# Hybrid transformer block: differential attention, mLSTM branch and gated feed-forward

A Trainium2 kernel in raw Bass, and a series of changes to it. Each change is traced through the code, then its result is given.

The kernel streams weights in numbered chunks: the sync queue loads each chunk into `w_raw`, ScalarE rounds it to `w_hi`, the vector engine forms the remainder in `w_lo`, and TensorE multiplies both parts into PSUM banks `acc`, and for the down projection into `aux` as well. Chunks 0 to 95 are the input projections in twelve groups of eight, chunks 96 to 127 the output projection, and the feed-forward chunks follow. Beside each chunk up to 127, ScalarE and the vector engine each run `small_work(n)`, which holds the norms, gates, softmax attention and mLSTM steps at fixed values of `n`, many of them given by the `AT_` constants and `LAG`; these steps work through the `aux` banks and shared SBUF buffers such as `stage`, `scaled` and `gated`. The engines are ordered only by counting semaphores: `hi_done`, `lo_done` and `chunk_used` pace the weight ring, and further semaphores order the hand-overs of the small work.

## The inputs

The reference program's inputs, by name, type and shape:

~~~text
x: float32 [1, 256, 2048]
norm1_w: float32 [1, 2048]
w_in: float32 [1, 2048, 6152]
conv_w: float32 [1, 4, 1024]
conv_b: float32 [1, 1024]
i_bias: float32 [1, 4]
f_bias: float32 [1, 4]
m_norm_w: float32 [1, 4, 256]
q_norm_w: float32 [1, 128]
k_norm_w: float32 [1, 128]
lambda_q1: float32 [1, 128]
lambda_k1: float32 [1, 128]
lambda_q2: float32 [1, 128]
lambda_k2: float32 [1, 128]
a_norm_w: float32 [1, 4, 256]
w_out: float32 [1, 2048, 2048]
norm2_w: float32 [1, 2048]
w_gate: float32 [1, 2048, 5632]
w_up: float32 [1, 2048, 5632]
w_down: float32 [1, 5632, 2048]
~~~

## The kernel

This version passes the check below. Parts that the changes do not touch are left out, as marked.

~~~python
import math
from contextlib import ExitStack
import numpy as np
import concourse.bass as bass
from concourse import mybir
F32 = mybir.dt.float32
F32R = mybir.dt.float32r
ALU = mybir.AluOpType
ACT = mybir.ActivationFunctionType
AX = mybir.AxisListType
P = 128
SEQ = 256
TT = SEQ // P
D = 2048
KT = D // P
D_FF = 5632
KF = D_FF // P
NG = 512
CH = 2 * NG
HEADS = 4
DQK = 128
DV = 256
CONV_W = 4
EPS = 1e-6
NEG = -1e30
LAM_INIT = 0.8 - 0.6 * math.exp(-0.3 * 0)
SCALE = DQK ** -0.5
RAW = 4
SPLIT = 4
C_MQK, C_MV, C_MO, C_IF = 0, 1024, 2048, 3072
C_AQ, C_AK, C_AV = 3080, 4104, 5128
G_AQ, G_AK, G_AV, G_MQ, G_MK, G_MV, G_MO = 0, 2, 4, 6, 7, 8, 10
IN_COLS = [C_AQ + NG * g for g in range(6)] + [NG * g for g in range(6)]
GC = KT // 2
IN_CHUNKS = len(IN_COLS) * GC
OUT0 = IN_CHUNKS
OUT_GROUPS = D // NG
FF0 = OUT0 + OUT_GROUPS * GC
FF_SLICES = D_FF // NG
FF_CHUNKS = 2 * GC
DOWN0 = FF0 + FF_SLICES * FF_CHUNKS
DOWN_CHUNKS = KF
R_N1, R_N2, R_MN, R_AN, R_CW, R_CB, R_QN, R_KN, R_LAM = 0, 16, 32, 40, 48, 80, 88, 89, 90
N_PAR = 94
AT_PAR, AT_GATES, AT_ROWS, AT_COLS = 5, 14, 18, 28
AT_SCORE = [39 + 5 * h for h in range(HEADS)]
AT_PT = [p + 4 for p in AT_SCORE]
AT_PV = [p + 5 for p in AT_SCORE]
AT_Y = [p + 7 for p in AT_SCORE]
AT_CONV = [GC * (G_MQ + 1) + 7, GC * (G_MK + 1) + 7]
AT_MS = [73 + 4 * h for h in range(HEADS)]
AT_MPV = [p + 4 for p in AT_MS]
AT_MY = [94, 99]
LAG = 3
def hybrid_block_kernel(nc, x, norm1_w, w_in, conv_w, conv_b, i_bias, f_bias, m_norm_w, q_norm_w,
# ... lines 56 to 58 left out
    with ctx:
        def sb(name, shape, dt=F32, stack=ctx, parts=P):
            return stack.enter_context(nc.sbuf_tensor(name, [parts] + shape, dt))
        def sem(name):
            return ctx.enter_context(nc.semaphore(name))
# ... lines 64 to 158 left out
        acc = [ctx.enter_context(nc.psum_tensor(f"acc{i}", [P, NG], F32)) for i in range(4)]
        aux = [ctx.enter_context(nc.psum_tensor(f"aux{i}", [P, NG], F32)) for i in range(4)]
# ... lines 161 to 244 left out
        def tiles(w):
            return w[0].rearrange("(k p) n -> p k n", p=P)
# ... lines 247 to 251 left out
        def _(sp):
            def load(n, src, slot, wait=True):
                if wait:
                    sp.wait_ge(lo_done, n - (RAW - 1))
                dst = w_raw[:, slot, :].rearrange("p (k n) -> p k n", k=src.shape[1])
                sp.dma_start(dst, src).then_inc(raw_landed[slot], 16)
# ... lines 258 to 263 left out
            with sp.Fori(1, OUT_GROUPS + 1) as g:
                for c in range(GC):
                    k = (2 * c + KT // 2) % KT
                    load(g * GC + (OUT0 - GC + c), wout_t[:, k:k + 2, bass.ds(g * NG - NG, NG)], c % RAW)
            with sp.Fori(1, FF_SLICES + 1) as i:
                for c in range(FF_CHUNKS):
# ... lines 270 to 313 left out
        CONSTS = 9
        @block.tensor
        def _(pe):
# ... lines 317 to 333 left out
            def turn(src, banks, done):
                for t in range(TT):
                    for b in range(4):
                        mm = pe.transpose(banks[t][:, P * b:P * (b + 1)], src[:, t, P * b:P * (b + 1)], ident[:])
                mm.then_inc(done, 1)
            def turn_x(b):
                pe.wait_ge(x_landed[b], 16)
                if b >= 2:
                    pe.wait_ge(turn_lo, 2 * (b - 1))
                turn(res[:, :, NG * b:NG * (b + 1)], aux[2 * (b % 2):2 * (b % 2) + 2], turned)
            def gates():
                pe.wait_ge(wif_lo, 1)
                pe.wait_ge(turn_lo, 8)
                for t in range(TT):
                    o = aux[2][:, 16 * t:16 * t + 16]
                    for k in range(KT):
                        a, b = act_hi[:, k, P * t:P * (t + 1)], act_lo[:, k, P * t:P * (t + 1)]
                        pe.matmul(o, a, w_if_parts[:, k, :], start=(k == 0), stop=False)
                        pe.matmul(o[:, 0:8], b, w_if_parts[:, k, 0:8], start=False, stop=(k == KT - 1))
                pe.matmul(aux[2][:, 32:34], ones[:], lam_prod, start=True, stop=True).then_inc(gates_done, 1)
            def gate_rows():
                pe.wait_ge(gates_read, 1)
                for j in range(2):
                    for t in range(TT):
                        mm = pe.transpose(aux[3][0:HEADS, SEQ * j + P * t:SEQ * j + P * (t + 1)],
                                          gate_cols[:, t, HEADS * j:HEADS * (j + 1)], ident[:])
                mm.then_inc(rows_turned, 1)
            def gate_columns():
                pe.wait_ge(rows_ready, 1)
                pe.wait_ge(lam_read, 1)
                for j, row in enumerate((a_row, neg_m)):
                    for t in range(TT):
                        o = 8 * j + 4 * t
                        mm = pe.transpose(aux[2][:, o:o + 4], row[:, P * t:P * (t + 1)], ident[0:4, 0:4])
                mm.then_inc(cols_turned, 1)
# ... lines 369 to 379 left out
            def turn_mat(h):
                pe.wait_ge(mat_ready, h + 1)
                if h:
                    pe.wait_ge(mat_out, h)
                for b in range(3):
                    mm = pe.transpose(aux[2][:, P * b:P * (b + 1)], a_mat[:, P * b:P * (b + 1)], ident[:])
                mm.then_inc(mat_turned, 1)
            def attend(h):
                pe.wait_ge(mat_out, h + 1)
                pe.wait_ge(av_ready, 2 * (h // 2 + 1))
                if h:
                    pe.wait_ge(y_mul, h)
                v = slice(DV * h, DV * (h + 1))
                pe.matmul(aux[3][:, 0:DV], a_turn[:, 0:P], av[:, 0, v], start=True, stop=True)
                pe.matmul(aux[3][:, DV:2 * DV], a_turn[:, P:2 * P], av[:, 0, v], start=True, stop=False)
                pe.matmul(aux[3][:, DV:2 * DV], a_turn[:, 2 * P:3 * P], av[:, 1, v],
                          start=False, stop=True).then_inc(pv_done, 1)
            def turn_y(h):
                pe.wait_ge(y_scaled, h + 1)
                for b in range(2):
                    for t in range(TT):
                        mm = pe.transpose(aux[3][:, SEQ * b + P * t:SEQ * b + P * (t + 1)],
                                          stage[:, t, P * b:P * (b + 1)], ident[:])
                mm.then_inc(y_turned, 1)
# ... lines 404 to 414 left out
            def lstm_scores(h):
                if h == 0:
                    pe.wait_ge(silu_done, 2)
                else:
                    pe.wait_ge(mw_ready, h)
                pe.matmul(aux[0][:, 0:SEQ], mk[:, h, 0:P], mq[:, h, :], start=True, stop=True)
                pe.matmul(aux[0][:, SEQ:SEQ + P], mk[:, h, P:SEQ], mq[:, h, P:SEQ], start=True, stop=True)
                pe.matmul(aux[1][:, 0:SEQ], select[:, h, :], neg_run[:], start=True,
                          stop=True).then_inc(m_scored, 1)
# ... lines 424 to 440 left out
            for n in range(IN_CHUNKS):
# ... lines 442 to 469 left out
                for h in range(HEADS):
                    if n == AT_SCORE[h]:
                        scores(h)
                    if n == AT_PT[h]:
                        turn_mat(h)
                    if n == AT_PV[h]:
                        attend(h)
                    if n == AT_Y[h]:
                        turn_y(h)
                    if n == AT_MS[h]:
                        lstm_scores(h)
                    if n == AT_MPV[h]:
                        lstm_attend(h)
                if g in (G_MQ + 1, G_MK + 1) and c == LAG:
                    turn_mqk(g - G_MQ - 1)
                if n == AT_MY[0]:
                    pe.wait_ge(stage_ready, 14)
                    turn(stage, aux[0:2], turned)
            for n in range(OUT0, FF0):
                g, c = divmod(n - OUT0, GC)
                if c == 0:
                    if g < 2:
# ... lines 492 to 500 left out
                chunk(n, n % SPLIT, [[b] for b in banks], (k, k + 1), 1, y_hi, y_lo, c == 0, c == GC - 1)
                if n == AT_MY[1]:
                    pe.wait_ge(stage_ready, 16)
                    pe.wait_ge(turn_lo, 10)
# ... lines 505 to 532 left out
            def turn_hidden(i):
                pe.wait_ge(hid_ready, i * 2)
                if isinstance(i, int):
                    pe.wait_ge(hid_lo_done, i * 2 - 2)
                else:
                    pe.wait_ge(hid_lo_done, i * 2 - 2 + 2 * 0)
                turn(stage, aux[0:2], hid_turned)
# ... lines 540 to 558 left out
        def _(act):
            steps = [0]
            def then(ins):
                steps[0] += 1
                ins.then_inc(act_step, 1)
                act.wait_ge(act_step, steps[0])
            def split_hi(n, slot):
                use = (n - slot) // RAW + 1 if isinstance(n, int) else None
                if use is not None:
                    act.wait_ge(raw_landed[slot], 16 * use)
                else:
                    raise NotImplementedError
                if n >= SPLIT:
                    act.wait_ge(chunk_used, n - (SPLIT - 1))
                act.activation(w_hi[:, slot, :], w_raw[:, slot, :], ACT.Copy).then_inc(hi_done, 1)
            def turned_hi(dst, j, wait, t):
                act.wait_ge(scaled_ready, j)
                act.activation(dst, scaled[:, t, :].rearrange("p (k s) -> p k s", k=4),
                               ACT.Copy).then_inc(turn_hi, 1)
            act.dma_start(par_rows[R_N1:R_N1 + KT, :], norm1_w[0].rearrange("(r c) -> r c", c=P)).then_inc(par_landed, 16)
            def x_hi(b):
                for t in range(TT):
                    turned_hi(act_hi[:, 4 * b:4 * b + 4, P * t:P * (t + 1)], 2 * b + t + 1, None, t)
            def x_squares(b):
                for t in range(TT):
                    if b:
                        act.wait_ge(x_squared, 2 * b - 1 + t)
                    act.activation(gated[:, t, :], res[:, t, NG * b:NG * (b + 1)], ACT.Square,
                                   accum_out=ss_x[:, t, b:b + 1]).then_inc(x_squared, 1)
            def par_copy(j):
                act.wait_ge(par_turned, j + 1)
                cols, src = [(slice(0, R_N2), acc[3]), (slice(R_N2, N_PAR), aux[0])][j]
                act.activation(par[:, cols], src[:, 0:cols.stop - cols.start], ACT.Copy).then_inc(par_ready, 1)
            def small_work(n):
                g, c = n // GC, n % GC
                if n in (1, 3, 5):
                    x_hi((n + 1) // 2)
                if n in (2, 4, 6, 7):
                    x_squares((2, 4, 6, 7).index(n))
                if n == 8:
                    act.wait_ge(x_tot, 1)
                    act.wait_ge(const_ready, CONSTS)
                    act.activation(root, tot, ACT.Sqrt, bias=eps, scale=1.0 / D).then_inc(x_root, 1)
                if n == 9:
                    par_copy(1)
                    act.wait_ge(wif_landed, 16)
                    act.activation(w_if_parts[:, :, 0:8], w_if[:], ACT.Copy).then_inc(wif_hi, 1)
                if 1 <= g <= 4 and c == LAG - 1:
                    act.wait_ge(chunk_used, g * GC)
                    banks = acc[2 * ((g - 1) % 2):2 * ((g - 1) % 2) + 2]
                    for t in range(TT):
                        act.activation(gated[:, t, :], banks[t][:], ACT.Square).then_inc(squared, 1)
                if 1 <= g <= 4 and c == LAG:
                    act.wait_ge(qk_var, g)
                    act.activation(qk_root, qk_v, ACT.Sqrt, bias=eps).then_inc(qk_rooted, 1)
                if 1 <= g <= 4 and c == 2 * LAG:
                    act.wait_ge(qk_turned, g)
                    dst, w = (aq, R_QN) if g <= 2 else (ak, R_KN)
                    b = 4 * ((g - 1) % 2)
                    for t in range(TT):
                        act.activation(dst[:, b:b + 4, P * t:P * (t + 1)],
                                       aux[t][:].rearrange("p (k s) -> p k s", k=4),
                                       ACT.Copy, scale=par[:, w:w + 1]).then_inc(qk_out, 1)
                if 5 <= g <= 10 and c == LAG - 1:
                    act.wait_ge(chunk_used, g * GC)
                    banks = acc[2 * ((g - 1) % 2):2 * ((g - 1) % 2) + 2]
                    for t in range(TT):
                        if g - 1 < G_MQ:
                            o = NG * (g - 1 - G_AV)
                            dst, src, done = av[:, t, o:o + NG], banks[t][:], av_ready
                        elif g - 1 < G_MV:
                            dst, src, done = stage[:, t, :], banks[t][:], stage_ready
                            act.wait_ge(y_turned, 3 if g - 1 == G_MQ else 4)
                        else:
                            o = 2 * (g - 1 - G_MV)
                            dst = mv[:, t, o:o + 2, 0:DV]
                            src, done = banks[t][:].rearrange("p (h d) -> p h d", h=2), mv_ready
                        act.activation(dst, src, ACT.Copy, scale=r1[:, t:t + 1]).then_inc(done, 1)
                if n == AT_GATES + LAG:
                    act.wait_ge(gates_read, 1)
                    act.activation(lam_exp, aux[2][:, 32:34], ACT.Exp).then_inc(lam_exped, 1)
                if n == AT_ROWS + LAG:
                    act.wait_ge(f_ready, 1)
                    then(act.activation(f_exp[:], f_abs[:], ACT.Exp, scale=-1.0))
                    act.activation(f_ln[:], f_exp[:], ACT.Ln, bias=one_col[0:HEADS, :]).then_inc(ln_ready, 1)
                if n == AT_COLS + LAG:
                    act.wait_ge(cols_read, 1)
                    act.activation(exp_nm, aux[2][:, 8:16], ACT.Exp).then_inc(cols_read, 1)
                for h in range(HEADS):
                    if n == AT_SCORE[h] + LAG + 1:
                        act.wait_ge(maxed, h + 1)
                        if h:
                            act.wait_ge(mat_ready, h)
                        for c in range(2):
                            act.activation(probs[:, c, 0:P], aux[1][:, P * c:P * (c + 1)], ACT.Exp,
                                           bias=a_nmax[:, c:c + 1], scale=SCALE, accum_out=a_sum[:, c:c + 1])
                            e = act.activation(probs[:, c, P:P + SEQ], aux[0][:, SEQ * c:SEQ * (c + 1)], ACT.Exp,
                                               bias=a_nmax[:, 2 + c:3 + c], scale=SCALE,
                                               accum_out=a_sum[:, 2 + c:3 + c])
                        e.then_inc(exped, 1)
                    if n == AT_PT[h] + 1:
                        act.wait_ge(mat_turned, h + 1)
                        if h:
                            act.wait_ge(pv_done, h)
                        act.activation(a_turn[:], aux[2][:, 0:P + SEQ], ACT.Copy).then_inc(mat_out, 1)
                    if n == AT_PV[h] + 2:
                        act.wait_ge(pv_done, h + 1)
                        for t in range(TT):
                            s = act.activation(gated[:, t, 0:DV], aux[3][:, DV * t:DV * (t + 1)], ACT.Square,
                                               accum_out=y_ss[:, t:t + 1])
                        then(s)
                        act.activation(y_root, y_ss, ACT.Sqrt, bias=eps, scale=1.0 / DV).then_inc(y_squared, 1)
                    if n == AT_Y[h] + LAG:
                        act.wait_ge(y_mul, h + 1)
                        act.activation(y_hi[:, 8 + 2 * h:10 + 2 * h, :],
                                       scaled[:, 0, :].rearrange("p (k s) -> p k s", k=2),
                                       ACT.Copy).then_inc(y_hi_done, 1)
                if g in (G_MQ + 1, G_MK + 1) and c == 2 * LAG:
                    j = g - G_MQ - 1
                    act.wait_ge(m_turned, j + 1)
                    if j:
                        act.wait_ge(silu_done, j)
                    for b in range(HEADS):
                        act.activation(conv[:, b, :], aux[b // 2][:, SEQ * (b % 2):SEQ * (b % 2 + 1)],
                                       ACT.Identity, bias=par[:, R_CB + 4 * j + b:R_CB + 4 * j + b + 1],
                                       scale=par[:, R_CW + 24 + 4 * j + b:R_CW + 24 + 4 * j + b + 1]
                                       ).then_inc(conv_first, 1)
                if n in (AT_CONV[0] + 2, AT_CONV[1] + 2):
                    j = int(n > AT_CONV[0] + 2)
                    act.wait_ge(conv_done, j + 1)
                    act.activation((mk if j else mq)[:], conv[:], ACT.Silu).then_inc(silu_done, 1)
                for h in range(HEADS):
                    if n == AT_MS[h] + LAG + 1:
                        act.wait_ge(m_masked, h + 1)
                        if h:
                            act.wait_ge(mw_ready, h)
                        act.activation(m_exp[:, 0:SEQ], m_arg[:, 0:SEQ], ACT.Exp, bias=a_col[:, h:h + 1])
                        act.activation(m_exp[:, SEQ:SEQ + P], m_arg[:, SEQ:SEQ + P], ACT.Exp,
                                       bias=a_col[:, 4 + h:5 + h]).then_inc(m_exped, 1)
                    if n == AT_MPV[h] + LAG:
                        for t in range(TT):
                            act.wait_ge(mnum_read, 2 * h + t + 1)
                            if h:
                                act.wait_ge(msq_done, h)
                            s = act.activation(gated[:, t, 0:DV], aux[2 + t][:, 0:DV], ACT.Square,
                                               accum_out=m_ss[:, 4 * t + h:4 * t + h + 1])
                        s.then_inc(msq_done, 1)
                if n == AT_MPV[3] + LAG:
                    act.wait_ge(m_var, 1)
                    act.activation(m_root, m_v2, ACT.Sqrt, bias=eps, scale=1.0 / DV).then_inc(m_rooted, 1)
                if n in (AT_MY[0] - 1, AT_MY[1] - 1):
                    j = int(n > AT_MY[0])
                    act.wait_ge(chunk_used, (G_MO + j + 1) * GC)
                    if j:
                        act.wait_ge(stage_ready, 14)
                    for t in range(TT):
                        act.activation(gated[:, t, :], acc[2 * j + t][:], ACT.Sigmoid,
                                       scale=r1[:, t:t + 1]).then_inc(sig_done, 1)
                if n in (AT_MY[0] + LAG, AT_MY[1] + LAG):
                    j = int(n > AT_MY[0] + LAG)
                    for t in range(TT):
                        turned_hi(y_hi[:, 4 * j:4 * j + 4, P * t:P * (t + 1)], 9 + 2 * j + t, None, t)
            def x1_squares(g):
                act.wait_ge(x1_ready, 2 * g + 2)
                for t in range(TT):
                    s = act.activation(gated[:, t, :], res[:, t, NG * g:NG * (g + 1)], ACT.Square,
                                       accum_out=ss_x1[:, t, g:g + 1])
                s.then_inc(x1_squared, 1)
            def x1_hi(g):
                for t in range(TT):
                    turned_hi(act_hi[:, 4 * g:4 * g + 4, P * t:P * (t + 1)], 13 + 2 * g + t, None, t)
            def hidden_hi(i):
                act.wait_ge(hid_turned, i)
                for t in range(TT):
                    act.activation(hid_hi[:, bass.ds(i * 4 - 4, 4), P * t:P * (t + 1)],
                                   aux[t][:].rearrange("p (k s) -> p k s", k=4), ACT.Copy).then_inc(hid_hi_done, 1)
            def gate(i, first):
                act.wait_ge(chunk_used, i * FF_CHUNKS + (FF0 + GC))
                if not first:
                    act.wait_ge(hid_ready, i * 2)
                for t in range(TT):
                    act.activation(gated[:, t, :], acc[t][:], ACT.Silu, scale=r2[:, t:t + 1]).then_inc(gate_act, 1)
            par_copy(0)
            for n in range(FF0):
# ... lines 743 to 745 left out
                small_work(n)
                if n > OUT0 + GC and (n - OUT0) % GC == LAG - 1:
                    x1_squares((n - OUT0) // GC - 1)
                if n > OUT0 + GC and (n - OUT0) % GC == 2 * LAG:
                    x1_hi((n - OUT0) // GC - 1)
            def ff_slice(i, first):
                for c in range(FF_CHUNKS):
# ... lines 753 to 775 left out
        def _(dve):
            steps = [0]
            def then(*instructions):
                for ins in instructions:
                    steps[0] += 1
                    ins.then_inc(dve_step, 1)
                dve.wait_ge(dve_step, steps[0])
            def split_lo(n, slot):
                dve.wait_ge(hi_done, n + 1)
                dve.tensor_tensor(w_lo[:, slot, :], w_raw[:, slot, :], w_hi[:, slot, :].bitcast(F32),
                                  ALU.subtract).then_inc(lo_done, 1)
            counts = {"scaled": 0, "turned": 0}
            def turned_out(banks, w, hi, lo):
                counts["turned"] += 1
                dve.wait_ge(turned, counts["turned"])
                if counts["scaled"]:
                    dve.wait_ge(turn_lo, counts["scaled"])
                for t in range(TT):
                    weights = par[:, w:w + 4].unsqueeze(2).to_broadcast([P, 4, P])
                    dve.tensor_tensor(scaled[:, t, :].rearrange("p (k s) -> p k s", k=4),
                                      banks[t][:].rearrange("p (k s) -> p k s", k=4), weights,
                                      ALU.mult).then_inc(scaled_ready, 1)
                for t in range(TT):
                    counts["scaled"] += 1
                    dve.wait_ge(turn_hi, counts["scaled"])
                    tok = slice(P * t, P * (t + 1))
                    dve.tensor_tensor(lo[:, :, tok], scaled[:, t, :].rearrange("p (k s) -> p k s", k=4),
                                      hi[:, :, tok].bitcast(F32), ALU.subtract).then_inc(turn_lo, 1)
            def x_block(b):
                turned_out(aux[2 * (b % 2):2 * (b % 2) + 2], R_N1 + 4 * b,
                           act_hi[:, 4 * b:4 * b + 4, :], act_lo[:, 4 * b:4 * b + 4, :])
            def small_work(n):
# ... lines 808 to 811 left out
                    dve.wait_ge(x_squared, 8)
                    dve.tensor_reduce(tot, ss_x, AX.X, ALU.add).then_inc(x_tot, 1)
                    dve.wait_ge(x_root, 1)
                    then(dve.reciprocal(r1, root))
                    dve.scalar_tensor_tensor(out=r1sq, in0=r1, scalar=1.0 / DQK, in1=r1, op0=ALU.mult,
                                             op1=ALU.mult).then_inc(r1_ready, 1)
                if n == 9:
                    dve.wait_ge(par_ready, 2)
                    dve.wait_ge(wif_hi, 1)
                    dve.tensor_tensor(w_if_parts[:, :, 8:16], w_if[:], w_if_parts[:, :, 0:8].bitcast(F32), ALU.subtract)
                    dve.tensor_tensor(lam_prod, par[:, R_LAM:R_LAM + 2], par[:, R_LAM + 2:R_LAM + 4],
                                      ALU.mult).then_inc(wif_lo, 1)
                if 1 <= g <= 4 and c == LAG - 1:
                    for t in range(TT):
                        dve.wait_ge(squared, 2 * (g - 1) + t + 1)
                        then(dve.tensor_reduce(qk_ss[:, 4 * t:4 * t + 4],
                                               gated[:, t, :].rearrange("p (h d) -> p h d", h=4), AX.X, ALU.add))
                    dve.wait_ge(r1_ready, 1)
                    for t in range(TT):
                        v = dve.tensor_scalar(qk_v[:, 4 * t:4 * t + 4], qk_ss[:, 4 * t:4 * t + 4],
                                              r1sq[:, t:t + 1], None, ALU.mult)
                    v.then_inc(qk_var, 1)
                if 1 <= g <= 4 and c == LAG + 1:
                    dve.wait_ge(qk_rooted, g)
                    then(dve.reciprocal(qk_f, qk_root))
                    then(dve.tensor_tensor(qk_n, qk_f, qk_f, ALU.mult))
                    then(dve.scalar_tensor_tensor(out=qk_n, in0=qk_v, scalar=EPS, in1=qk_n, op0=ALU.add,
                                                  op1=ALU.mult))
                    then(dve.tensor_scalar(qk_n, qk_n, -0.5, 1.5, ALU.mult, ALU.add))
                    then(*[dve.scalar_tensor_tensor(out=qk_f[:, 4 * t:4 * t + 4], in0=qk_f[:, 4 * t:4 * t + 4],
                                                    scalar=r1[:, t:t + 1], in1=qk_n[:, 4 * t:4 * t + 4],
                                                    op0=ALU.mult, op1=ALU.mult) for t in range(TT)])
                    banks = acc[2 * ((g - 1) % 2):2 * ((g - 1) % 2) + 2]
                    if g >= 2:
                        dve.wait_ge(qk_turned, g - 1)
                    for t in range(TT):
                        f = qk_f[:, 4 * t:4 * t + 4].unsqueeze(2).to_broadcast([P, 4, P])
                        dve.tensor_tensor(stage[:, t, :].rearrange("p (h d) -> p h d", h=4),
                                          banks[t][:].rearrange("p (h d) -> p h d", h=4), f,
                                          ALU.mult).then_inc(stage_ready, 1)
                if n == AT_GATES + LAG:
                    dve.wait_ge(gates_done, 1)
                    then(*[dve.tensor_scalar(gate_part[:, t, :], aux[2][:, 16 * t:16 * t + 8], r1[:, t:t + 1],
                                             None, ALU.mult) for t in range(TT)])
                    for t in range(TT):
# ... lines 857 to 872 left out
                                                  op0=ALU.min, op1=ALU.subtract))
                    then(dve.tensor_tensor_scan(f_sum[:], log_f[:], zero_row[:], 0.0, ALU.add, ALU.add))
                    then(dve.scalar_tensor_tensor(out=a_row[:], in0=aux[3][0:HEADS, 0:SEQ],
                                                  scalar=bias_if[:, 0:1], in1=f_sum[:], op0=ALU.add,
                                                  op1=ALU.subtract))
                    then(dve.tensor_tensor_scan(m_run[:], a_row[:], a_row[:], NEG, ALU.max, ALU.max))
                    dve.tensor_scalar(neg_run[:], m_run[:], -1.0, None, ALU.mult)
                    dve.scalar_tensor_tensor(out=neg_m[:], in0=f_sum[:], scalar=-1.0, in1=m_run[:],
                                             op0=ALU.mult, op1=ALU.subtract).then_inc(rows_ready, 1)
                if n == AT_COLS + LAG:
                    dve.wait_ge(cols_turned, 1)
                    dve.tensor_copy(a_col, aux[2][:, 0:8]).then_inc(cols_read, 1)
                for h in range(HEADS):
                    if n == AT_SCORE[h] + LAG:
                        dve.wait_ge(scored, h + 1)
                        t0 = aux[1][:, 0:SEQ].rearrange("p (c k) -> p c k", c=2)
                        t1 = aux[0][:].rearrange("p (c k) -> p c k", c=2)
                        then(dve.tensor_tensor(t0[:, :, 64:P], t0[:, :, 64:P], chunk_mask[:], ALU.add),
                             dve.tensor_tensor(t1[:, :, 192:SEQ], t1[:, :, 192:SEQ], chunk_mask[:], ALU.add))
                        then(dve.tensor_reduce(a_max[:, 0:2], t0, AX.X, ALU.max),
                             dve.tensor_reduce(a_max[:, 2:4], t1, AX.X, ALU.max))
                        dve.tensor_scalar(a_nmax, a_max, -SCALE, None, ALU.mult).then_inc(maxed, 1)
                    if n == AT_SCORE[h] + LAG + 1:
                        dve.wait_ge(exped, h + 1)
                        then(dve.reciprocal(a_rec, a_sum))
                        then(*[dve.tensor_scalar(a_mix[:, t:t + 1], a_rec[:, 2 * t + 1:2 * t + 2], neg_lam,
                                                 None, ALU.mult) for t in range(TT)])
                        parts = (slice(0, P), slice(P, P + SEQ))
                        then(*[dve.tensor_scalar(a_tmp[:, parts[t]], probs[:, 1, parts[t]], a_mix[:, t:t + 1],
                                                 None, ALU.mult) for t in range(TT)])
                        if h:
                            dve.wait_ge(mat_turned, h)
                        for t in range(TT):
                            m = dve.scalar_tensor_tensor(out=a_mat[:, parts[t]], in0=probs[:, 0, parts[t]],
                                                         scalar=a_rec[:, 2 * t:2 * t + 1], in1=a_tmp[:, parts[t]],
                                                         op0=ALU.mult, op1=ALU.add)
                        m.then_inc(mat_ready, 1)
                    if n == AT_PV[h] + LAG:
                        dve.wait_ge(y_squared, h + 1)
                        then(dve.reciprocal(y_rec, y_root))
                        then(dve.tensor_scalar(y_f, y_rec, 1.0 - LAM_INIT, None, ALU.mult))
                        dve.wait_ge(qk_turned, 4)
                        if h:
                            dve.wait_ge(y_turned, h)
                        if h == HEADS - 1:
                            dve.wait_ge(m_turned, 1)
                        for t in range(TT):
                            s = dve.tensor_scalar(stage[:, t, 0:DV], aux[3][:, DV * t:DV * (t + 1)],
                                                  y_f[:, t:t + 1], None, ALU.mult)
                        s.then_inc(y_scaled, 1)
                    if n == AT_Y[h] + LAG:
                        dve.wait_ge(y_turned, h + 1)
                        w = par[:, R_AN + 2 * h:R_AN + 2 * h + 2].unsqueeze(2).to_broadcast([P, 2, SEQ])
                        dve.tensor_tensor(scaled[:, 0, :].rearrange("p (k s) -> p k s", k=2),
                                          aux[3][:].rearrange("p (k s) -> p k s", k=2), w,
                                          ALU.mult).then_inc(y_mul, 1)
                        dve.wait_ge(y_hi_done, h + 1)
                        ks = slice(8 + 2 * h, 10 + 2 * h)
                        dve.tensor_tensor(y_lo[:, ks, :], scaled[:, 0, :].rearrange("p (k s) -> p k s", k=2),
                                          y_hi[:, ks, :].bitcast(F32), ALU.subtract).then_inc(y_lo_done, 1)
                for j, start in enumerate(AT_CONV):
                    if n in (start, start + 1, start + 2):
                        shift = n - start + 1
                        for b in range(HEADS):
                            if shift == 1:
                                dve.wait_ge(conv_first, 4 * j + 2 * (b // 2) + 2)
                            w = R_CW + 8 * (CONV_W - 1 - shift) + 4 * j + b
                            o = SEQ * (b % 2)
                            tap = dve.scalar_tensor_tensor(
                                out=conv[:, b, shift:SEQ], in0=aux[b // 2][:, o:o + SEQ - shift],
                                scalar=par[:, w:w + 1], in1=conv[:, b, shift:SEQ], op0=ALU.mult, op1=ALU.add)
                            if shift < CONV_W - 1:
                                steps[0] += 1
                                tap.then_inc(dve_step, 1)
                        if shift < CONV_W - 1:
                            dve.wait_ge(dve_step, steps[0])
                    if n == start + 2:
                        tap.then_inc(conv_done, 1)
                for h in range(HEADS):
                    if n == AT_MS[h] + LAG:
                        dve.wait_ge(m_scored, h + 1)
                        dve.tensor_tensor(m_arg[:, 0:SEQ], aux[1][:, 0:SEQ], causal[:], ALU.add)
                        dve.tensor_tensor(m_arg[:, SEQ:SEQ + P], aux[1][:, P:SEQ], causal[:, 0:P],
                                          ALU.add).then_inc(m_masked, 1)
                    if n == AT_MS[h] + LAG + 1:
                        dve.wait_ge(m_exped, h + 1)
                        if h:
                            dve.wait_ge(mpv_done, h)
                        dve.scalar_tensor_tensor(out=m_w[:], in0=aux[0][:, 0:P + SEQ], scalar=SCALE, in1=m_exp[:],
                                                 op0=ALU.mult, op1=ALU.mult).then_inc(mw_ready, 1)
                    if n == AT_MPV[h] + LAG:
                        dve.wait_ge(mpv_done, h + 1)
                        for t in range(TT):
                            dve.tensor_copy(m_num[:, t, h, :], aux[2 + t][:, 0:DV + 1]).then_inc(mnum_read, 1)
                if n == AT_MPV[3] + LAG:
                    dve.wait_ge(mnum_read, 8)
                    dve.wait_ge(msq_done, 4)
                    den = m_num[:, :, :, DV:DV + 1].rearrange("p t h o -> p t (h o)")
                    den8 = m_den.rearrange("p (t h) -> p t h", t=TT)
                    then(dve.scalar_tensor_tensor(out=den8, in0=den, scalar=-1.0, in1=den, op0=ALU.mult,
                                                  op1=ALU.max))
                    then(dve.tensor_tensor(m_den, m_den, exp_nm, ALU.max))
                    then(dve.reciprocal(m_rec, m_den))
                    then(dve.tensor_tensor(m_v, m_ss, m_rec, ALU.mult))
                    dve.tensor_tensor(m_v2, m_v, m_rec, ALU.mult).then_inc(m_var, 1)
                    dve.wait_ge(m_rooted, 1)
                    then(dve.reciprocal(m_v, m_root))
                    then(dve.tensor_tensor(m_rec, m_rec, m_v, ALU.mult))
                if n in (AT_MY[0] - 1, AT_MY[1] - 1):
                    j = int(n > AT_MY[0])
                    if j:
                        dve.wait_ge(turned, 5)
                    else:
                        dve.wait_ge(m_turned, 2)
                    for t in range(TT):
                        dve.wait_ge(sig_done, 2 * j + t + 1)
                        for b in range(2):
                            h = 2 * j + b
                            s = dve.scalar_tensor_tensor(
                                out=stage[:, t, DV * b:DV * (b + 1)], in0=m_num[:, t, h, 0:DV],
                                scalar=m_rec[:, 4 * t + h:4 * t + h + 1], in1=gated[:, t, DV * b:DV * (b + 1)],
                                op0=ALU.mult, op1=ALU.mult)
                        s.then_inc(stage_ready, 1)
                if n in (AT_MY[0] + LAG, AT_MY[1] + LAG):
                    j = int(n > AT_MY[0] + LAG)
                    turned_out(aux[0:2], R_MN + 4 * j, y_hi[:, 4 * j:4 * j + 4, :], y_lo[:, 4 * j:4 * j + 4, :])
            def free_group(n):
                g, c = n // GC, n % GC
                if 1 <= g <= len(IN_COLS) and c == LAG + 2:
                    last = {G_AQ: (stage_ready, 2), G_AQ + 1: (stage_ready, 4), G_AK: (stage_ready, 6),
                            G_AK + 1: (stage_ready, 8), G_AV: (av_ready, 2), G_AV + 1: (av_ready, 4),
                            G_MQ: (stage_ready, 10), G_MK: (stage_ready, 12), G_MV: (mv_ready, 2),
                            G_MV + 1: (mv_ready, 4), G_MO: (sig_done, 2), G_MO + 1: (sig_done, 4)}[g - 1]
                    dve.wait_ge(*last)
                    dve.sem_inc(acc_free, 1)
            def x1_group(g):
                dve.wait_ge(chunk_used, OUT0 + (g + 1) * GC)
                for t in range(TT):
                    r = res[:, t, NG * g:NG * (g + 1)]
                    dve.tensor_tensor(r, r, acc[2 * (g % 2) + t][:], ALU.add).then_inc(x1_ready, 1)
            def x1_block(g):
                turned_out(aux[0:2], R_N2 + 4 * g, act_hi[:, 4 * g:4 * g + 4, :], act_lo[:, 4 * g:4 * g + 4, :])
            def hidden(i):
                dve.wait_ge(chunk_used, i * FF_CHUNKS + FF0)
                dve.wait_ge(gate_act, i * 2)
                if isinstance(i, int):
                    dve.wait_ge(hid_turned, i - 1)
                for t in range(TT):
                    dve.scalar_tensor_tensor(out=stage[:, t, :], in0=acc[2 + t][:], scalar=r2[:, t:t + 1],
                                             in1=gated[:, t, :], op0=ALU.mult, op1=ALU.mult).then_inc(hid_ready, 1)
            def hidden_lo(i):
                for t in range(TT):
                    dve.wait_ge(hid_hi_done, i * 2 + (t - 1))
                    ks, tok = bass.ds(i * 4 - 4, 4), slice(P * t, P * (t + 1))
                    dve.tensor_tensor(hid_lo[:, ks, tok], aux[t][:].rearrange("p (k s) -> p k s", k=4),
                                      hid_hi[:, ks, tok].bitcast(F32), ALU.subtract).then_inc(hid_lo_done, 1)
            for n in range(FF0):
# ... lines 1030 to 1034 left out
                free_group(n)
                if n > OUT0 + GC and (n - OUT0) % GC == LAG - 1:
                    x1_group((n - OUT0) // GC - 1)
                if n > OUT0 + GC and (n - OUT0) % GC == 2 * LAG:
                    x1_block((n - OUT0) // GC - 1)
            def ff_slice(i, first):
                for c in range(FF_CHUNKS):
# ... lines 1042 to 1058 left out
            def output(p):
                banks = [[acc[0], acc[1], aux[2], aux[3]], [acc[2], acc[3], aux[0], aux[1]]][p]
                for j in range(4):
                    if p:
                        dve.wait_ge(bank_done, j + 1)
                    else:
                        dve.wait_ge(chunk_used, DOWN0 + KF)
                    col, t = CH * p + NG * (j // 2), j % 2
                    r = res[:, t, col:col + NG]
                    dve.tensor_tensor(r, r, banks[j][:], ALU.add).then_inc(out_ready, 1)
# ... lines 1069 to 1077 left out
_INS = ['x', 'norm1_w', 'w_in', 'conv_w', 'conv_b', 'i_bias', 'f_bias', 'm_norm_w', 'q_norm_w', 'k_norm_w',
        'lambda_q1', 'lambda_k1', 'lambda_q2', 'lambda_k2', 'a_norm_w', 'w_out', 'norm2_w', 'w_gate',
        'w_up', 'w_down']
def kernel(**inputs):
# ... lines 1082 to 1085 left out
    for name in _INS:
        a = np.ascontiguousarray(inputs[name])
        arrays[f"in_{name}"] = a
        args.append(nc.dram_tensor(f"in_{name}", a.shape, mybir.dt.from_np(a.dtype), kind="ExternalInput").ap())
    args.append(nc.dram_tensor("out_0", (1, SEQ, D), F32, kind="ExternalOutput").ap())
# ... lines 1091 to 1094 left out
~~~

## The check

Each version is built for the chip and then run in the instruction-level simulator with its race detector on. The run must end, and the outputs must be finite and agree with the reference within bounds. A version can fail by a data race (a PSUM bank conflict among them), a semaphore race, a deadlock, NaN or inf, wrong values, a read of memory that it has not written, or a refusal by the build. The simulator fills memory that was never written with NaN and refuses most reads of bytes that still belong to an earlier tile.

## Change 1, to the kernel above

~~~diff
--- before.py
+++ after.py
@@ -831,7 +831,7 @@
                         v = dve.tensor_scalar(qk_v[:, 4 * t:4 * t + 4], qk_ss[:, 4 * t:4 * t + 4],
                                               r1sq[:, t:t + 1], None, ALU.mult)
                     v.then_inc(qk_var, 1)
-                if 1 <= g <= 4 and c == LAG + 1:
+                if 1 <= g <= 4 and c == LAG:
                     dve.wait_ge(qk_rooted, g)
                     then(dve.reciprocal(qk_f, qk_root))
                     then(dve.tensor_tensor(qk_n, qk_f, qk_f, ALU.mult))
@@ -892,7 +892,6 @@
                         then(dve.tensor_reduce(a_max[:, 0:2], t0, AX.X, ALU.max),
                              dve.tensor_reduce(a_max[:, 2:4], t1, AX.X, ALU.max))
                         dve.tensor_scalar(a_nmax, a_max, -SCALE, None, ALU.mult).then_inc(maxed, 1)
-                    if n == AT_SCORE[h] + LAG + 1:
                         dve.wait_ge(exped, h + 1)
                         then(dve.reciprocal(a_rec, a_sum))
                         then(*[dve.tensor_scalar(a_mix[:, t:t + 1], a_rec[:, 2 * t + 1:2 * t + 2], neg_lam,
~~~

The vector engine's query/key normalisation moves from `c == LAG + 1` to `c == LAG`, and its softmax mixing joins the masking and maximum at `AT_SCORE[h] + LAG`. Two things are to be checked: whether ScalarE can signal `exped` from step `AT_SCORE[h] + LAG + 1` while the vector engine waits one step earlier, and whether `qk_rooted` and `qk_turned` can reach their awaited counts at `c == LAG`.

`AT_SCORE` is 39, 44, 49, 54, so the vector engine parks on `exped` in step n = 42, 47, 52 or 57, after signalling `maxed`. ScalarE signals `exped` in step n + 1. On the way its `split_hi` awaits `chunk_used` n - 2 and the matching `load` awaits `lo_done` n - 2, both resting on splits up to chunk n - 3, already issued. Step 58 also holds `act.wait_ge(y_turned, 3 if g - 1 == G_MQ else 4)`. `turn_y(2)` needs `y_scaled` 3, and the block at `AT_PV[2] + LAG` = 57 belongs to iteration h = 2, run before h = 3 parks. `mat_ready` h came with the previous head, so `exped` arrives.

At `c == LAG`, n is 8g + 3. ScalarE's Sqrt needs `qk_var` g, signalled by the vector engine in step 8g + 2. `split_hi` of chunk 8g + 3 awaits `chunk_used` 8g, which ScalarE already awaited before the `squared` increments consumed in that step.

ScalarE awaited `qk_turned` g - 1 in step 8g - 2, ahead of those squares, so that count stands too. The banks are still held, since `free_group` acts at `c == LAG + 2`.

Verdict: it passes the check.

Result: the version passed the check.

## Change 2, to the kernel above

~~~diff
--- before.py
+++ after.py
@@ -715,7 +715,7 @@
                         act.activation(gated[:, t, :], acc[2 * j + t][:], ACT.Sigmoid,
                                        scale=r1[:, t:t + 1]).then_inc(sig_done, 1)
                 if n in (AT_MY[0] + LAG, AT_MY[1] + LAG):
-                    j = int(n > AT_MY[0] + LAG)
+                    j = int(n > OUT0)
                     for t in range(TT):
                         turned_hi(y_hi[:, 4 * j:4 * j + 4, P * t:P * (t + 1)], 9 + 2 * j + t, None, t)
             def x1_squares(g):
@@ -994,7 +994,7 @@
                                 op0=ALU.mult, op1=ALU.mult)
                         s.then_inc(stage_ready, 1)
                 if n in (AT_MY[0] + LAG, AT_MY[1] + LAG):
-                    j = int(n > AT_MY[0] + LAG)
+                    j = int(n > OUT0)
                     turned_out(aux[0:2], R_MN + 4 * j, y_hi[:, 4 * j:4 * j + 4, :], y_lo[:, 4 * j:4 * j + 4, :])
             def free_group(n):
                 g, c = n // GC, n % GC
~~~

In both engines' `small_work`, the half index `j` at the two `AT_MY[...] + LAG` steps is now computed by comparing `n` with `OUT0`. Two things are to be checked: whether `n > OUT0` yields 0 at `AT_MY[0] + LAG` and 1 at `AT_MY[1] + LAG`, and whether the `scaled_ready` counts that `turned_hi` awaits match the increments `turned_out` has issued by then.

`OUT0` is `IN_CHUNKS` = 12 × 8 = 96, and `AT_MY` is 94, 99. The two steps are n = 97 and n = 102. Both exceed 96, so `j` is 1 in both; the first half never gets `j` = 0.

The four x blocks bring `scaled_ready`, `turn_hi` and `turn_lo` to 8, the count `gates` awaits with `pe.wait_ge(turn_lo, 8)`. In step 97 the vector engine's `turned_out` issues two products, raising `scaled_ready` to 10, then parks on `dve.wait_ge(turn_hi, counts["scaled"])` with 9. ScalarE's `turned_hi` asks for `9 + 2 * j + t` = 11 at t = 0 and parks, leaving `turn_hi` at 8. Each needs the other's next increment. `split_lo` of chunk 98 lies behind the vector engine's wait, so the 99th `lo_done` never comes and the weight ring stops.

A second fault is that with `j` = 1 twice, `y_hi[:, 0:4, :]` and its `y_lo` half are never written. The projection starts at k = 8 and comes to k = 0 at chunk 100, so the stop in step 97 is met first.

Verdict: it deadlocks.

Result: the version deadlocked.

~~~text
DeadlockException: Deadlock detected!
simulate(): machine quiescent with 45 timeline(s) still parked — deadlock:
  core 0 I-2452: parked on DeviceAcquire { device: Engine { engine: PE, component: WAIT_STAGE }, role: OTHER, parts: DeviceParts { mask: 65535, mode: 0 } }
  core 0 I-2452: parked on SemWait { wait: SyncWait { sync_type: semaphore, id: 105, ant_name: Some("lo_done"), wait_mode: sem_ge_imm, wait_value: Some(99), wait_reg: None }, receive_overhead_ns: 29 }
  core 0 I-2453: parked on DeviceAcquire { device: Engine { engine: PE, component: WAIT_STAGE }, role: OTHER, parts: DeviceParts { mask: 65535, mode: 0 } }
  core 0 I-2454: parked on DeviceAcquire { device: Engine { engine: PE, component: WAIT_STAGE }, role: OTHER, parts: DeviceParts { mask: 65535, mode: 0 } }
[cut]
~~~

## Change 3, to the kernel above

~~~diff
--- before.py
+++ after.py
@@ -907,7 +907,7 @@
                                                          scalar=a_rec[:, 2 * t:2 * t + 1], in1=a_tmp[:, parts[t]],
                                                          op0=ALU.mult, op1=ALU.add)
                         m.then_inc(mat_ready, 1)
-                    if n == AT_PV[h] + LAG:
+                    if n == AT_PV[h] + 2:
                         dve.wait_ge(y_squared, h + 1)
                         then(dve.reciprocal(y_rec, y_root))
                         then(dve.tensor_scalar(y_f, y_rec, 1.0 - LAM_INIT, None, ALU.mult))
@@ -954,7 +954,6 @@
                         dve.tensor_tensor(m_arg[:, 0:SEQ], aux[1][:, 0:SEQ], causal[:], ALU.add)
                         dve.tensor_tensor(m_arg[:, SEQ:SEQ + P], aux[1][:, P:SEQ], causal[:, 0:P],
                                           ALU.add).then_inc(m_masked, 1)
-                    if n == AT_MS[h] + LAG + 1:
                         dve.wait_ge(m_exped, h + 1)
                         if h:
                             dve.wait_ge(mpv_done, h)
~~~

The vector engine scales the attention output one step earlier, at `AT_PV[h] + 2`, and forms `m_w` directly after masking at `AT_MS[h] + LAG`. Two things are to be checked: whether `y_squared`, `y_turned` and `m_turned` can reach their awaited counts at `AT_PV[h] + 2`, and whether ScalarE can reach its `m_exped` signal at `AT_MS[h] + LAG + 1` while the vector engine waits one step earlier.

`AT_PV` is 44, 49, 54, 59, so the scaling runs in steps 46, 51, 56, 61. ScalarE signals `y_squared` in the same step, needing `pv_done` h + 1. `attend(h)` awaits `mat_out` h + 1 from ScalarE step `AT_PV[h]` and `y_mul` h from the vector engine's step `AT_Y[h - 1] + LAG` = `AT_PV[h]`; both lie two steps back. In that same block the vector engine awaited `y_turned` h, so that count stands. For h = 3, `m_turned` 1 comes from `turn_mqk(0)` at TensorE step 59, on `stage` rows ScalarE copied in step 58, ahead of step 61.

`AT_MS` is 73, 77, 81, 85. The vector engine signals `m_masked` and parks on `m_exped` in step 76, 80, 84 or 88; ScalarE answers one step later. Its `split_hi` there needs `chunk_used` n - 2, with n the vector engine's step, resting on earlier splits. In steps 80, 84, 88 ScalarE first awaits `mnum_read` 2h' + 1 and 2h' + 2 for the previous head h'. The vector engine issues both copies in iteration h', before iteration h' + 1 parks. `mw_ready` for that head came four steps earlier, so ScalarE reaches its exponentials.

Verdict: it passes the check.

Result: the version passed the check.

## Change 4, to the kernel above

~~~diff
--- before.py
+++ after.py
@@ -645,7 +645,7 @@
                     act.wait_ge(cols_read, 1)
                     act.activation(exp_nm, aux[2][:, 8:16], ACT.Exp).then_inc(cols_read, 1)
                 for h in range(HEADS):
-                    if n == AT_SCORE[h] + LAG + 1:
+                    if n == AT_SCORE[h] + LAG:
                         act.wait_ge(maxed, h + 1)
                         if h:
                             act.wait_ge(mat_ready, h)
@@ -688,7 +688,7 @@
                     act.wait_ge(conv_done, j + 1)
                     act.activation((mk if j else mq)[:], conv[:], ACT.Silu).then_inc(silu_done, 1)
                 for h in range(HEADS):
-                    if n == AT_MS[h] + LAG + 1:
+                    if n == AT_MS[h] + LAG:
                         act.wait_ge(m_masked, h + 1)
                         if h:
                             act.wait_ge(mw_ready, h)
~~~

ScalarE computes the attention exponentials and the `m_exp` exponentials one step earlier, at `AT_SCORE[h] + LAG` and `AT_MS[h] + LAG`. Two things are to be checked: whether the vector engine can signal `maxed` and `mat_ready` without work ScalarE issues after its wait, and whether `m_masked` and `mw_ready` can likewise arrive where `AT_MS[h + 1] + LAG` coincides with `AT_MPV[h] + LAG`.

ScalarE awaits `maxed` h + 1 in step n = 42, 47, 52 or 57, and the vector engine signals it in its own step n. Before it there, iteration h - 1 scales the attention output, needing `y_squared` h from ScalarE step `AT_PV[h - 1] + 2` = n - 1. Then comes `scored` h + 1, from `scores(h)` at TensorE step n - 3. ScalarE issued both contributions earlier. Meeting in one step is possible: `act.wait_ge(y_mul, h + 1)` in the starting kernel is likewise answered in the vector engine's same step. `mat_ready` h comes from step `AT_SCORE[h - 1] + LAG + 1` = n - 4, after the previous head's `exped`.

For the mLSTM part, steps 80, 84, 88 serve `AT_MPV[h] + LAG` and `AT_MS[h + 1] + LAG`. Both engines loop over `h`. In iteration h the vector engine copies the two numerators, raising `mnum_read` to 2h + 2, and ScalarE squares on that. In iteration h + 1 the vector engine masks after `m_scored` h + 2 and raises `m_masked`, with no ScalarE wait between. `mw_ready` h + 1 was signalled in step `AT_MS[h] + LAG + 1`, three steps earlier, so the exponentials proceed.

Verdict: it passes the check.

Result: the version passed the check.
